# A change to a kernel

A Trainium2 kernel in raw Bass. Each change is traced through the code before it is run; then its result is given, and at the end why.

## The inputs

From the reference program:

~~~python
D_MODEL = 1024
BATCH = 1
SEQ = 512
DEPTH = 2
GRID_W = 64
CTX_LEN = 256
EPS = 1e-6
POOL_WINDOWS = (2, 4, 8, 16)
POOL_GROUPS = len(POOL_WINDOWS)
POOL_GROUP_DIM = D_MODEL // 8
POOL_WIDTH = POOL_GROUPS * POOL_GROUP_DIM
SGU_HEADS = 4
SGU_HEAD_DIM = D_MODEL // 8
SGU_WIDTH = SGU_HEADS * SGU_HEAD_DIM
CHUNK = 128
AB_IN = 2 * POOL_WIDTH + 3 * SGU_WIDTH
AB_MIX = POOL_WIDTH + SGU_WIDTH
FNET_HEADS = 4
FNET_HEAD_DIM = D_MODEL // 8
FNET_WIDTH = FNET_HEADS * FNET_HEAD_DIM
MLA_HEADS = 8
QK_NOPE = 64
QK_ROPE = 32
V_DIM = 64
Q_LORA = D_MODEL // 4
KV_LORA = D_MODEL // 8
MLA_WIDTH = MLA_HEADS * V_DIM
CD_IN = 2 * FNET_WIDTH + Q_LORA + KV_LORA + QK_ROPE + MLA_WIDTH
CD_MIX = FNET_WIDTH + MLA_WIDTH
ROPE_AXIS = QK_ROPE // 2
ROPE_BASE = 10000.0
Q_BLOCK = 128
ALPHA = (2 * DEPTH) ** 0.25
BETA = (8 * DEPTH) ** -0.25
N_EVEN = (DEPTH + 1) // 2
N_ODD = DEPTH // 2
CHUNK_2 = 64
HEAD_DIM = 64
N_HEADS_TOTAL = D_MODEL // HEAD_DIM
N_HEADS_B = N_HEADS_TOTAL // 4
def setup_inputs(seed=0):
    out = dict(first_inputs(seed))
    for name, value in second_inputs(seed + 1).items():
        if name != "x":
            out[name + "_2"] = value
    return out
def setup_inputs(seed=0):
    import zlib
    import numpy as np
    out = dict(_drawn_inputs(seed))
    spreads = {}
    factors = {'ctx': 8.0,
     'c_ctx': 5.279,
     'ab_b_mod': 8.0,
     'ab_pool_scale': 8.0,
     'ab_sgu_b': 8.0,
     'cd_b_mod': 8.0,
     'cd_q_norm': 8.0,
     'cd_kv_norm': 8.0,
     'cd_w_q_up': 6.632,
     'diff_lambda_k1_2': 8.0,
     'rel_bias_2': 2.681}
    for name, (base, spread) in spreads.items():
        noise = np.random.default_rng([zlib.crc32(name.encode()), seed]).standard_normal(out[name].shape)
        drawn = base * np.exp(spread * noise) if base else spread * noise
        out[name] = __import__('jax').numpy.asarray(drawn.astype(out[name].dtype))
    for name, factor in factors.items():
        out[name] = (out[name] * factor).astype(out[name].dtype)
    return out
~~~

## The kernel

This version passes the check below. Parts that the changes do not touch are left out, as marked.

~~~python
from contextlib import ExitStack
import math
import numpy as np
import concourse.bass as bass
from concourse import mybir
F32 = mybir.dt.float32
F32R = mybir.dt.float32r
ACT = mybir.ActivationFunctionType
ALU = mybir.AluOpType
AX = mybir.AxisListType
P = 128
D = 1024
KT = D // P
L = 512
LC = 256
LA = L + LC
NT = L // P
NC = LC // P
BANK = 512
# ... lines 20 to 23 left out
HALO = 8
FF = 2816
FT = FF // P
NOPE, ROPE, HEADS = 64, 32, 8
# ... lines 28 to 37 left out
class Engine:
    def __init__(self, sem):
        self.sem, self.count, self.queue, self.seen = sem, 0, [], {}
    def wait(self, marks):
        for sem, value in marks:
            if value > self.seen.get(id(sem), 0):
                self.seen[id(sem)] = value
                self.queue.append(lambda eng, s=sem, v=value: eng.wait_ge(s, v))
    def op(self, build, after=(), mark=True):
        self.wait(after)
        if not mark:
            self.queue.append(build)
            return None
        self.count += 1
        self.queue.append(lambda eng, b=build, s=self.sem: b(eng).then_inc(s, 1))
        return (self.sem, self.count)
    def now(self):
        return [(self.sem, self.count)] if self.count else []
class Slot:
    def __init__(self, *tiles):
        self.tiles, self.free = tiles, []
class Ring:
    def __init__(self, slots):
        self.slots, self.at = slots, 0
    def take(self):
        self.at += 1
        return self.slots[(self.at - 1) % len(self.slots)]
def build(nc, A, out):
    ctx = ExitStack()
    names = [0]
    def sem(name):
        return ctx.enter_context(nc.semaphore(name))
    def sb(scope, name, shape, dt=F32):
        names[0] += 1
        return scope.enter_context(nc.sbuf_tensor(f"{name}_{names[0]}", shape, dt))
    with ctx:
        pe, act, dve, pool = (Engine(sem(n)) for n in ("pe_done", "act_done", "dve_done", "pool_done"))
        sp = Engine(None)
        dma_sems = []
        def load(dst, src, after=(), s=None):
            if s is None:
                s = [sem(f"landed_{len(dma_sems)}"), 0]
                dma_sems.append(s)
            s[1] += 16
            sp.wait(after)
            sp.queue.append(lambda eng, s0=s[0]: eng.dma_start(dst, src).then_inc(s0, 16))
            return (s[0], s[1])
        psum = ctx.enter_context(nc.psum_tensor("psum", [P, 8 * BANK], F32))
        bank_free = {b: [] for b in range(8)}
        def bank(b, n=BANK, off=0):
            return psum[:, b * BANK + off:b * BANK + off + n]
        raw_ring = Ring([Slot(sb(ctx, "raw", [P, 2048]), [sem(f"raw_landed_{i}"), 0]) for i in range(2)])
        split_ring = Ring([Slot(sb(ctx, "w_hi", [P, 2048], F32R), sb(ctx, "w_lo", [P, 2048], F32R))
                           for _ in range(2)])
        X = sb(ctx, "X", [P, NT, D])
        cols = sb(ctx, "cols", [P, NVEC])
        ident = sb(ctx, "ident", [P, P])
        ones = sb(ctx, "ones", [P, P])
        half = sb(ctx, "minus_half", [P, 8])
        work_ring = Ring([Slot(sb(ctx, "work", [P, BANK])) for _ in range(3)])
        stat_ring = Ring([Slot(sb(ctx, "stat", [P, 32])) for _ in range(8)])
        def fence():
            marks = pe.now() + act.now() + dve.now() + pool.now()
            for e in (pe, act, dve, pool, sp):
                e.wait([m for m in marks if m[0] is not e.sem])
            for e in (act, dve, pool):
                e.wait(e.now())
            return marks
# ... lines 106 to 108 left out
        def add_cols(w, c0, n, split=True):
# ... lines 110 to 115 left out
        for c0 in range(0, 2560, CW):
            add_cols(A["ab_w_in"][0], c0, CW)
        add_down(A["ab_w_out"][0], D)
        add_down(A["ab_w_out"][0], D)
        for c0, n in ((0, 256), (256, 256), (512, 256), (768, 256), (1024, 256), (1280, 160), (1440, 256), (1696, 256)):
            add_cols(A["cd_w_in"][0], c0, n)
# ... lines 122 to 129 stand in the diff
                    for c0, n in MIX_CHUNKS:
                        add_cols(A["w_in_2"][layer], c0, n)
                    add_down(A["w_out_2"][layer], D)
                for c0 in range(0, FF, CW):
                    add_cols(A[f"ffn{f}_w_gate_2"][layer], c0, CW)
                    add_cols(A[f"ffn{f}_w_up_2"][layer], c0, CW)
# ... lines 136 to 142 left out
        def top_up():
            while len(raws) < len(plan) and (len(raws) < 2 or consumed[len(raws) - 2]):
                src, nk, n, _ = plan[len(raws)]
                slot = raw_ring.take()
                dst = slot.tiles[0][:, 0:nk * n].rearrange("p (k n) -> p k n", k=nk)
                raws.append((slot, load(dst, src, slot.free, slot.tiles[1])))
        def prepare_chunk():
# ... lines 150 to 153 left out
            _, nk, n, split = plan[i]
# ... lines 155 to 182 left out
        def next_chunk(beside=False):
            if not beside:
                release()
            if not ready_chunks:
                prepare_chunk()
            c = ready_chunks.pop(0)
            in_use.append(c)
            if not beside and not ready_chunks:
                prepare_chunk()
            return c
# ... lines 193 to 195 left out
        def take2():
            if rot.at % 2:
                rot.take()
            b = rot.take()
            rot.take()
            return b
        def mm(o, lhsT, rhs, start, stop, after=(), mark=False):
            return pe.op(lambda e: e.matmul(o, lhsT, rhs, start=start, stop=stop, skip_group_check=True), after, mark)
        def mm3(o, st_hi, st_lo, mv_hi, mv_lo, start, stop, after=(), mark=False):
# ... lines 205 to 207 left out
        def tt(eng, o, a, b, op, after=()):
            return eng.op(lambda e: e.tensor_tensor(o, a, b, op), after)
        def ts(o, a, s1, s2, op0, op1, after=()):
            if op1 is None:
                return dve.op(lambda e: e.tensor_scalar(o, a, s1, None, op0), after)
            return dve.op(lambda e: e.tensor_scalar(o, a, s1, s2, op0, op1), after)
        def stt(o, a, s, b, op0, op1, after=()):
            return dve.op(lambda e: e.scalar_tensor_tensor(out=o, in0=a, scalar=s, in1=b, op0=op0, op1=op1), after)
        def actv(o, a, func, after=(), **kw):
            return act.op(lambda e: e.activation(o, a, func, **kw), after)
        def split_pair(hi, lo, src, after):
            made_hi = actv(hi, src, ACT.Copy, after)
            made_lo = tt(dve, lo, src, hi.bitcast(F32), ALU.subtract, [made_hi] + list(after))
            return [made_hi, made_lo]
        def work(n=BANK):
            slot = work_ring.take()
            return slot, slot.tiles[0][:, 0:n]
        def stat():
            slot = stat_ring.take()
            return slot, slot.tiles[0]
        def rsqrt(o, a, n, scale, after):
            biased = ts(a, a, scale, EPS, ALU.mult, ALU.add, after)
            return tt(pool, o, a, half[:, 0:n], ALU.pow, [biased, made_half])
# ... lines 231 to 244 left out
        bank_free[0] = [cols_in]
# ... lines 246 to 286 left out
        def turn(src, dst_hi, dst_lo, off, scale, shift, after, banks=None):
            marks = []
            for h in range(2):
# ... lines 290 to 295 left out
                pv = bank(b).rearrange("p (k n) -> p k n", k=4)
# ... lines 297 to 310 left out
        def project(c, j, n, hi, lo, ranges, ready, sink, take=take1):
            for r, (off, width) in enumerate(ranges):
                b = take()
                for k in range(KT):
                    m = mm3(psum[0:n, b * BANK:b * BANK + width], c.hi[:, k, j:j + n], c.lo[:, k, j:j + n],
                            hi[:, k, off:off + width], lo[:, k, off:off + width], k == 0, k == KT - 1,
                            c.ready + list(ready) + bank_free[b], mark=k == KT - 1)
                bank_free[b] = sink(r, psum[0:n, b * BANK:b * BANK + width], m)
        def project_tokens(c, hi, lo, tiles, ready, sink, take=take1):
            for t_ in tiles:
                b = take()
                for k in range(KT):
                    m = mm3(bank(b, c.n), hi[:, k, t_ * P:(t_ + 1) * P], lo[:, k, t_ * P:(t_ + 1) * P],
                            c.hi[:, k, :], c.lo[:, k, :], k == 0, k == KT - 1,
                            c.ready + list(ready) + bank_free[b], mark=k == KT - 1)
                bank_free[b] = sink(t_, bank(b, c.n), m)
        def down(nk, hi, lo, offs, ready, sink, follow=None):
            def part(c, ch, i, off, mark):
                for h in range(2):
                    b = 2 * i + h
                    for kk in range(2):
# ... lines 332 to 338 stand in the diff
            for ch in range(chunks - 2):
                c = next_chunk()
                for i, off in enumerate(offs):
                    part(c, ch, i, off, ch < 1 or i == len(offs) - 1)
            pair = [next_chunk(), next_chunk(beside=True)]
# ... lines 344 to 375 left out
        h_hi = sb(first, "h_hi", [P, KT, LA], F32R)
        h_lo = sb(first, "h_lo", [P, KT, LA], F32R)
        CTX = sb(ctx_scope, "CTX", [P, NC, D])
        mod_scope = ExitStack()
        mod_ring = Ring([Slot(sb(mod_scope, "mod_w", [P, KT, CW]), [sem(f"mod_w_landed_{i}"), 0]) for i in range(6)])
# ... lines 381 to 388 left out
        for _ in range(6):
# ... lines 390 to 417 left out
        RANGES = ((0, L), (L, LC))
# ... lines 419 to 426 left out
        bank_free[7] = [sgu_w_ready]
# ... lines 428 to 452 left out
                def v_sink(t_, ps, m, ch=ch):
                    slot, s_ = stat()
                    for j in range(2):
                        o = 20 * j
                        a = dve.op(lambda e, j=j, o=o: e.bn_stats(s_[:, o:o + 6], ps[:, j * P:(j + 1) * P]), [m] + slot.free)
                        a = dve.op(lambda e, o=o: e.bn_aggr(s_[:, o + 6:o + 8], s_[:, o:o + 6]), [a])
                        r = rsqrt(s_[:, o + 8:o + 9], s_[:, o + 7:o + 8], 1, 1.0, [a])
                        hd = 2 * (ch - 6) + j
                        d = ts(v_norm[:, t_, hd * P:(hd + 1) * P], ps[:, j * P:(j + 1) * P], s_[:, o + 6:o + 7],
                               s_[:, o + 8:o + 9], ALU.subtract, ALU.mult, [r, a])
                    slot.free = [d]
                    v_marks.append(d)
                    return [d]
# ... lines 466 to 496 left out
        h_read = pe.now()
        mix_marks = []
# ... lines 499 to 527 left out
        rows_ready = [load(g_row[:, :], A["ab_ln_g"][0].partition_broadcast(P), pe.now() + dve.now() + act.now(), s=row_sems[0]),
                      load(b_row[:, :], A["ab_ln_b"][0].partition_broadcast(P), s=row_sems[1])]
        x_marks, c_marks = [], []
        def x_sink(i, y, m):
            done, ready = residual_layer_norm(X[:, i, :], y, gate_rows[:, 0, :], g_row[:, :], b_row[:, :], [m] + gates_ready)
# ... lines 533 to 537 left out
        def x_follow(i):
            h_ready.extend(turn(X[:, i, :], h_hi, h_lo, i * P, scale_odd[:, :, 0], mod_cd[:, 0:8, 0],
                                [x_marks[i]] + odd_ready, (2 * i, 2 * i + 1)))
        def c_follow(i):
            h_ready.extend(turn(CTX[:, i, :], h_hi, h_lo, L + i * P, scale_odd[:, :, 1], mod_cd[:, 0:8, 1],
                                [c_marks[i]] + odd_ready, (2 * i, 2 * i + 1)))
        def c_sink(i, y, m):
# ... lines 545 to 552 stand in the diff
        ctx_scope.close()
        cd = ExitStack()
        silu_dg = sb(cd, "silu_dgate", [P, 4, L])
        cqT = sb(cd, "cqT", [P, 2, L])
        ckvT = sb(cd, "ckvT", [P, LA])
        krT = sb(cd, "krT", [P, LA])
        fourier = ExitStack()
# ... lines 560 to 624 left out
        h_read = pe.now()
        mix_marks, spec_marks, cs_free = [], [], []
# ... lines 627 to 667 left out
        o_tok = sb(mla, "o_tok", [P, NT, HEADS * 64])
# ... lines 669 to 685 left out
        for t_ in range(6):
# ... lines 687 to 693 left out
        o_marks = []
        def head_tensors(hd):
            slot = head_ring.take()
            kT, qT = slot.tiles
            for off, n in RANGES:
# ... lines 699 to 701 left out
                k_up = actv(kT[0:NOPE, off:off + n], psum[0:NOPE, b * BANK:b * BANK + n], ACT.Copy, [m] + slot.free)
                bank_free[b] = [k_up]
            kr = pool.op(lambda e: e.tensor_copy(kT[NOPE:QK, :], krT[NOPE:QK, :]), [kr_ready] + lat_marks + slot.free)
            b = take1()
            for k in range(2):
                m = mm(psum[0:QK, b * BANK:(b + 1) * BANK], q_up[:, k, hd * QK:(hd + 1) * QK], cqT[:, k, :], k == 0, k == 1,
                       bank_free[b], mark=True)
            q = actv(qT[:, :], psum[0:QK, b * BANK:(b + 1) * BANK], ACT.Copy, [m] + slot.free)
# ... lines 710 to 716 stand in the diff
                heads[hd] = head_tensors(hd)
            slot, kT, qT, ready = heads[hd]
            b = take2()
            for j, (off, n) in enumerate(RANGES):
                m = mm(bank(b + j, n), qT[:, t_ * P:(t_ + 1) * P], kT[:, off:off + n], True, True, ready + bank_free[b + j], mark=True)
            if t_ == NT - 1:
                slot.free = [m]
            s = psum[:, b * BANK:b * BANK + LA]
            sslot, s_ = stat()
            mx = dve.op(lambda e: e.tensor_reduce(s_[:, 0:1], s, AX.X, ALU.max), [m] + sslot.free)
            nm = ts(s_[:, 1:2], s_[:, 0:1], -SC, None, ALU.mult, None, [mx])
            ps = p_ring.take()
# ... lines 729 to 738 stand in the diff
                m = pe.op(lambda e, k=k, bb=bb: e.transpose(bank(bb, P, (k % 4) * P), pr[:, k * P:(k + 1) * P], ident[:, :]),
# ... lines 740 to 748 stand in the diff
            b = take1()
            for k in range(6):
                m = mm(bank(b, 64), pt.tiles[0][:, k * P:(k + 1) * P], v_all[:, k, hd * 64:(hd + 1) * 64], k == 0, k == 5,
                       ready + v_marks + bank_free[b], mark=True)
            pt.free = [m]
            d = ts(o_tok[:, t_, hd * 64:(hd + 1) * 64], bank(b, 64), s_[:, 3:4], None, ALU.mult, None, [m, rc])
# ... lines 755 to 757 left out
        seq = [(hd, t_) for hd in range(HEADS) for t_ in range(NT)]
# ... lines 759 to 766 left out
        for t_ in range(NT):
# ... lines 768 to 777 left out
        fence()
        mla.close()
        cd.close()
        tail = ExitStack()
        g_row = sb(tail, "g_row", [P, D])
        b_row = sb(tail, "b_row", [P, D])
        free = pe.now() + dve.now() + act.now()
# ... lines 785 to 791 stand in the diff
        second = ExitStack()
        h_hi = sb(second, "n_hi", [P, KT, L], F32R)
        h_lo = sb(second, "n_lo", [P, KT, L], F32R)
        wide_ring = Ring([Slot(sb(second, "wide", [P, D])) for _ in range(2)])
        post_g = sb(second, "post_g", [P, D])
        post_free = fence()
        def rms_turn(g_name, layer, t_, x_ready, banks=None):
# ... lines 799 to 804 left out
            marks = turn(wide[:, :], h_hi, h_lo, t_ * P, col(g_name, 8 * layer, 8), None, [d], banks)
            ws.free = pe.now()
            return marks
        def residual_rms(weight, g_ready, x_new):
            def sink(i, y, m):
                (slot, s_), ws = stat(), wide_ring.take()
                wide = ws.tiles[0]
                sq = actv(wide[:, :], y, ACT.Square, [m] + ws.free + slot.free, accum_out=s_[:, 0:1])
                r = rsqrt(s_[:, 1:2], s_[:, 0:1], 1, 1.0 / D, [sq])
                if weight != 1.0:
                    r = ts(s_[:, 1:2], s_[:, 1:2], weight, None, ALU.mult, None, [r])
                d = stt(wide[:, :], y, s_[:, 1:2], post_g[:, :], ALU.mult, ALU.mult, [r, sq, g_ready])
                slot.free = [d]
                x_new[i] = tt(dve, X[:, i, :], X[:, i, :], wide[:, :], ALU.add, [d])
                ws.free = [x_new[i]]
                return [sq, d]
            return sink
# ... lines 822 to 826 left out
        ready = []
        for t_ in range(NT):
            ready += rms_turn("ffn1_pre_g_2", 0, t_, x_marks[t_])
        def ffn(f, layer, ready, post_free, next_g, next_layer):
            g_ready = load(post_g[:, :], A[f"ffn{f}_post_g_2"][layer].partition_broadcast(P), post_free, s=post_sem)
            scope = ExitStack()
            act_hi = sb(scope, "ff_hi", [P, FT, L], F32R)
            act_lo = sb(scope, "ff_lo", [P, FT, L], F32R)
            marks = []
            for ch in range(FF // CW):
# ... lines 837 to 846 left out
                for j in range(2):
                    def up_sink(r, ps, m, j=j, ch=ch):
                        slot, w, s_ = gates[j]
                        d = tt(dve, w, w, ps, ALU.mult, [m, s_])
                        k = 2 * ch + j
                        slot.free = split_pair(act_hi[:, k, :], act_lo[:, k, :], w, [d])
                        marks.extend(slot.free)
                        return [d]
# ... lines 855 to 861 stand in the diff
            return new, next_ready, free
        def mixing(layer, ready, post_free):
            lam_init = 0.8 - 0.6 * math.exp(-0.3 * layer)
            g_ready = load(post_g[:, :], A["mix_post_g_2"][layer].partition_broadcast(P), post_free, s=post_sem)
            sc = ExitStack()
            q_a, k_a, q_c, k_c = (sb(sc, n, [P, 3, L]) for n in ("q_a", "k_a", "q_c", "k_c"))
            q_b, k_b = (sb(sc, n, [P, 2, L]) for n in ("q_b", "k_b"))
            v_a, v_c = (sb(sc, n, [P, NT, 384]) for n in ("v_a", "v_c"))
            v_b = sb(sc, "v_b", [P, NT, 256])
            far = sb(sc, "far_bias", [P, 6])
            dist = sb(sc, "distance", [P, L])
            strict = sb(sc, "strict", [P, 2, P])
            tri = sb(sc, "suffix_tri", [P, P])
# ... lines 875 to 885 stand in the diff
                             (far[:, :], A["l_far_bias"][layer].partition_broadcast(P)),
                             (dist[:, :], A["k_distance"]), (strict[:, :, :], A["k_strict"].rearrange("s p n -> p s n")),
                             (tri[:, :], A["k_tri"]), (sub_g[:, :], A["diff_subln_g_2"][layer].partition_broadcast(P)),
                             (lam[:, 0, :], A["diff_lambda_q1_2"][layer].partition_broadcast(P)),
                             (lam[:, 1, :], A["diff_lambda_k1_2"][layer].partition_broadcast(P)),
# ... lines 891 to 897 left out
            ex = actv(lam_s[:, 2:4], lam_s[:, 0:2], ACT.Exp, [d])
            d = tt(dve, lam_s[:, 4:5], lam_s[:, 2:3], lam_s[:, 3:4], ALU.subtract, [ex])
            lam_ready = ts(lam_s[:, 5:6], lam_s[:, 4:5], -1.0, -lam_init, ALU.mult, ALU.add, [d])
            g_scaled = ts(sub_g[:, :], sub_g[:, :], 1.0 - lam_init, None, ALU.mult, None, [in_])
            marks = {n: [] for n in "abc"}
            def put(dst, name, scale):
                def sink(r, ps, m):
                    d = actv(dst, ps, ACT.Copy, [m], scale=scale)
                    marks[name].append(d)
                    return [d]
                return sink
            feature = {}
            for i in range(3):
                feature[i * P] = (q_a[:, i, :], "a", 0.125)
                feature[384 + i * P] = (k_a[:, i, :], "a", 1.0)
                feature[1920 + i * P] = (q_c[:, i, :], "c", 0.125)
                feature[2304 + i * P] = (k_c[:, i, :], "c", 1.0)
            for i in range(2):
# ... lines 916 to 945 stand in the diff
                if width > near:
                    d = ts(w[:, 0:width - near], bank(b, width - near), far[:, h:h + 1], None, ALU.add, None, [m])
# ... lines 948 to 1124 stand in the diff
            _, ready, post_free = ffn(1, layer, ready, post_free, "mix_pre_g_2", layer)
            _, ready, post_free = mixing(layer, ready, post_free)
            more = layer + 1 < DEPTH
            x_ready, ready, post_free = ffn(2, layer, ready, post_free, "ffn1_pre_g_2" if more else None, layer + 1)
        stored = [sem("stored"), 0]
        for t_ in range(NT):
            last = load(out[0, t_ * P:(t_ + 1) * P, :], X[:, t_, :], [x_ready[t_]], s=stored)
# ... lines 1132 to 1177 left out
def kernel(**inputs):
# ... lines 1179 to 1188 left out
    A = {n: nc.dram_tensor(f"in_{n}", a.shape, mybir.dt.from_np(a.dtype), kind="ExternalInput").ap()
# ... lines 1190 to 1194 left out
~~~

## The check

Each version is built for the chip and then run in the instruction-level simulator with its race detector on. The run must end, and the outputs must be finite and agree with the reference within bounds. A version can fail by a data race, a semaphore race, a deadlock, NaN or inf, wrong values, a read of memory that it has not written, or a refusal by the build. The simulator fills memory that was never written with NaN and refuses most reads of bytes that still belong to an earlier tile.

## Change 1, to the kernel above

~~~diff
--- before.py
+++ after.py
@@ -122,8 +122,8 @@
         for c0 in (0, 256):
             plan.append((A["cd_fnet_w"][0][:, c0:c0 + 256].rearrange("(k p) n -> p k n", p=P), 4, 256, True))
         add_down(A["cd_w_out"][0], D)
-        MIX_CHUNKS = [(0, 256), (256, 256), (512, 256), (768, 256), (1024, 128), (1152, 256), (1408, 256),
-                      (1664, 256), (1920, 256), (2176, 256), (2432, 256), (2688, 256), (2944, 128)]
+        MIX_CHUNKS = [(1920, 256), (2176, 256), (2432, 256), (2688, 256), (2944, 128), (0, 256), (256, 256), (512, 256),
+                      (768, 256), (1024, 128), (1152, 256), (1408, 256), (1664, 256)]
         for layer in range(DEPTH):
             for f in (1, 2):
                 if f == 2:
@@ -332,7 +332,7 @@
                         k = 2 * ch + kk
                         m = mm3(bank(b), hi[:, k, off:off + P], lo[:, k, off:off + P],
                                 c.hi[:, kk, h * BANK:(h + 1) * BANK], c.lo[:, kk, h * BANK:(h + 1) * BANK],
-                                k == 0, k == nk - 1, c.ready + list(ready) + bank_free[b],
+                                k == 0, k == nk - 1, c.ready + list(ready[i]) + bank_free[b],
                                 mark=mark and h == 1 and kk == 1)
                 return m
             chunks = nk // 2
@@ -545,8 +545,8 @@
             done, ready = residual_layer_norm(CTX[:, i, :], y, gate_rows[:, 1, :], g_row[:, :], b_row[:, :], [m] + gates_ready)
             c_marks.append(ready)
             return done
-        down(KT, h_hi, h_lo, [L + t_ * P for t_ in range(NC)], mix_marks, c_sink, c_follow)
-        down(KT, h_hi, h_lo, [t_ * P for t_ in range(NT)], mix_marks, x_sink, x_follow)
+        down(KT, h_hi, h_lo, [L + t_ * P for t_ in range(NC)], [mix_marks] * NC, c_sink, c_follow)
+        down(KT, h_hi, h_lo, [t_ * P for t_ in range(NT)], [mix_marks] * NT, x_sink, x_follow)
         gates_ready = [gate_row(0, odd_ready + x_marks, mod_cd)]
         fence()
         tail.close()
@@ -710,7 +710,6 @@
             bank_free[b] = [q]
             q = rope(qT, [q])
             return slot, kT, qT, [k_up, kr, q]
-        items = []
         heads = {}
         def mla_scores(hd, t_):
             if t_ == 0:
@@ -729,10 +728,9 @@
             pr = ps.tiles[0]
             ex = actv(pr[:, :], s, ACT.Exp, [nm] + ps.free, bias=s_[:, 1:2], scale=SC, accum_out=s_[:, 2:3])
             bank_free[b] = bank_free[b + 1] = [ex]
-            rc = dve.op(lambda e: e.reciprocal(s_[:, 3:4], s_[:, 2:3]), [ex])
-            return ps, pr, sslot, s_, ex, rc
+            return ps, pr, sslot, s_, ex
         def mla_turn(it):
-            ps, pr, sslot, s_, ex, rc = it
+            ps, pr, sslot, s_, ex = it
             b = take2()
             for k in range(6):
                 bb = b + k // 4
@@ -740,9 +738,10 @@
                           [ex] + bank_free[bb], mark=True)
             ps.free = [m]
             pt = pT_ring.take()
-            c1 = actv(pt.tiles[0][:, 0:384], psum[:, b * BANK:b * BANK + 384], ACT.Copy, [m] + pt.free)
-            c2 = dve.op(lambda e: e.tensor_copy(pt.tiles[0][:, 384:LA], psum[:, b * BANK + 384:b * BANK + LA]), [m, c1] + pt.free)
-            bank_free[b] = bank_free[b + 1] = [c1, c2]
+            c1 = actv(pt.tiles[0][:, 0:BANK], bank(b), ACT.Copy, [m] + pt.free)
+            c2 = dve.op(lambda e: e.tensor_copy(pt.tiles[0][:, BANK:LA], bank(b + 1, LA - BANK)), [m] + pt.free)
+            bank_free[b], bank_free[b + 1] = [c1], [c2]
+            rc = dve.op(lambda e: e.reciprocal(s_[:, 3:4], s_[:, 2:3]), [ex])
             return pt, [c1, c2], sslot, s_, rc
         def mla_values(it, hd, t_):
             pt, ready, sslot, s_, rc = it
@@ -785,7 +784,7 @@
         rows_ready = [load(g_row[:, :], A["cd_ln_g"][0].partition_broadcast(P), free, s=row_sems[0]),
                       load(b_row[:, :], A["cd_ln_b"][0].partition_broadcast(P), s=row_sems[1])]
         x_marks = []
-        down(KT, h_hi, h_lo, [t_ * P for t_ in range(NT)], mix_marks, x_sink)
+        down(KT, h_hi, h_lo, [t_ * P for t_ in range(NT)], [mix_marks] * NT, x_sink)
         fence()
         tail.close()
         first.close()
@@ -855,7 +854,7 @@
                     project(c, j * P, P, h_hi, h_lo, RANGES[:1], ready, up_sink)
             new = [None] * NT
             next_ready = []
-            down(FT, act_hi, act_lo, [t_ * P for t_ in range(NT)], marks, residual_rms(0.5, g_ready, new),
+            down(FT, act_hi, act_lo, [t_ * P for t_ in range(NT)], [marks] * NT, residual_rms(0.5, g_ready, new),
                  follow_with(next_g, next_layer, new, next_ready))
             free = fence()
             scope.close()
@@ -875,11 +874,16 @@
             lam = sb(sc, "lambda", [P, 4, 32])
             lam_s = sb(sc, "lambda_stats", [P, 8])
             sub_g = sb(sc, "subln_g", [P, 64])
-            soft_scope, stick_scope = ExitStack(), ExitStack()
-            bias = sb(soft_scope, "band_bias", [P, 6, 256])
-            o_tok = sb(soft_scope, "o_tok", [P, NT, 640])
-            score_ring = Ring([Slot(w.tiles[0][:, k * L:(k + 1) * L]) for k in range(2) for w in wide_ring.slots])
-            turned_ring = Ring([Slot(sb(soft_scope, "scoresT", [P, L])) for _ in range(2)])
+            bias = sb(sc, "band_bias", [P, 6, 256])
+            o_tok = sb(sc, "o_tok", [P, NT, 640])
+            squares = sb(sc, "squares", [P, 256])
+            w0, w1 = (w.tiles[0] for w in wide_ring.slots)
+            a_ring = Ring([Slot(w0[:, 0:L]), Slot(w0[:, L:D])])
+            map_rings = [Ring([Slot(w1[:, 0:L]), Slot(w1[:, L:D])]), Ring([Slot(sb(sc, "scores", [P, L]))])]
+            turned = {"a": Ring(work_ring.slots[0:2]), "b": Ring(work_ring.slots[2:3])}
+            starts = {0: 0, 1: 512, 3: 896, 2: 1024}
+            SW = 1280
+            stick_ring = Ring([Slot(sb(sc, "softplus", [P, SW]), sb(sc, "log_weights", [P, SW])) for _ in range(2)])
             clear = post_free
             consts = [sem(f"mix_consts_{layer}"), 0]
             for dst, src in ((bias[:, :, :], A["l_band_bias"][layer].rearrange("h q k -> q h k")),
@@ -916,30 +920,13 @@
                 feature[1152 + i * P] = (q_b[:, i, :], "b", 1.0)
                 feature[1408 + i * P] = (k_b[:, i, :], "b", 1.0)
             values = ((768, 1152, v_a, "a"), (1664, 1920, v_b, "b"), (2688, 3072, v_c, "c"))
-            proj_banks, soft_banks = Ring([0, 1, 2, 3]), Ring([4, 5, 6, 7])
-            def turn_probs(slot, width, t_, ready):
-                b = soft_banks.take()
-                for k in range(t_ + 1):
-                    m = pe.op(lambda e, k=k: e.transpose(bank(b, P, k * P), slot.tiles[0][:, k * P:(k + 1) * P], ident[:, :]),
-                              list(ready) + bank_free[b], mark=True)
-                slot.free = [m]
-                pt = turned_ring.take()
-                d = actv(pt.tiles[0][:, 0:width], bank(b, width), ACT.Copy, [m] + pt.free)
-                bank_free[b] = [d]
-                return pt, d
-            def apply_values(pt, d, v, c0, t_, name):
-                b = soft_banks.take()
-                for k in range(t_ + 1):
-                    m = mm(bank(b, 64), pt.tiles[0][:, k * P:(k + 1) * P], v[:, k, c0:c0 + 64], k == 0, k == t_,
-                           [d] + marks[name] + bank_free[b], mark=True)
-                pt.free = [m]
-                return b, m
+            proj_banks, soft_banks, stick_banks = Ring([0, 1]), Ring([2, 3, 4]), Ring([5, 6, 7])
             def a_scores(h, t_):
                 width, p0 = (t_ + 1) * P, 64 * (h % 2)
                 b = soft_banks.take()
                 m = mm(bank(b, width), q_a[p0:p0 + 64, h // 2, t_ * P:(t_ + 1) * P], k_a[p0:p0 + 64, h // 2, 0:width], True, True,
                        marks["a"] + bank_free[b], mark=True)
-                slot, (sslot, s_) = score_ring.take(), stat()
+                slot, (sslot, s_) = a_ring.take(), stat()
                 w = slot.tiles[0][:, 0:width]
                 near = min(width, 256)
                 d = tt(dve, w[:, width - near:width], bank(b, near, width - near), bias[:, h, 256 - near:256], ALU.add, [m, masked] + slot.free)
@@ -948,177 +935,237 @@
                 bank_free[b] = [d]
                 mx = dve.op(lambda e: e.tensor_reduce(s_[:, 0:1], w, AX.X, ALU.max, negate=True), [d] + sslot.free)
                 ex = actv(w, w, ACT.Exp, [mx], bias=s_[:, 0:1], accum_out=s_[:, 1:2])
-                rc = dve.op(lambda e: e.reciprocal(s_[:, 2:3], s_[:, 1:2]), [ex])
-                return slot, width, [ex], sslot, s_, rc
+                return slot, w, sslot, s_, ex
             def b_scores(h, t_):
                 width = (t_ + 1) * P
                 sslot, s_ = stat()
-                slope = 2.0 ** (-8.0 * (h + 1) / 4)
-                sc_ = 32 ** -0.5
-                got = []
+                slope, sc_ = 2.0 ** (-8.0 * (h + 1) / 4), 32 ** -0.5
+                maps = []
                 for mp in range(2):
                     blk = 2 * h + mp
                     p0 = 32 * (blk % 4)
                     b = soft_banks.take()
                     m = mm(bank(b, width), q_b[p0:p0 + 32, blk // 4, t_ * P:(t_ + 1) * P], k_b[p0:p0 + 32, blk // 4, 0:width], True, True,
                            marks["b"] + bank_free[b], mark=True)
-                    slot = score_ring.take()
+                    slot, o = map_rings[mp].take(), 4 * mp
                     w = slot.tiles[0][:, 0:width]
-                    o = 4 * mp
                     d = stt(w, dist[:, L - width:L], slope / sc_, bank(b, width), ALU.mult, ALU.add, [m, in_] + slot.free)
                     bank_free[b] = [d]
                     mx = dve.op(lambda e, o=o, w=w: e.tensor_reduce(s_[:, o:o + 1], w, AX.X, ALU.max), [d] + sslot.free)
                     mx = ts(s_[:, o + 1:o + 2], s_[:, o:o + 1], -sc_, None, ALU.mult, None, [mx])
                     ex = actv(w, w, ACT.Exp, [mx], bias=s_[:, o + 1:o + 2], scale=sc_, accum_out=s_[:, o + 2:o + 3])
-                    rc = dve.op(lambda e, o=o: e.reciprocal(s_[:, o + 3:o + 4], s_[:, o + 2:o + 3]), [ex])
-                    got.append((slot, w, rc, ex))
-                d = tt(dve, s_[:, 8:9], s_[:, 7:8], lam_s[:, 5:6], ALU.mult, [got[1][2], lam_ready])
-                d = ts(got[1][1], got[1][1], s_[:, 8:9], None, ALU.mult, None, [d, got[1][3]])
-                d = stt(got[0][1], got[0][1], s_[:, 3:4], got[1][1], ALU.mult, ALU.add, [d, got[0][2], got[0][3]])
-                got[1][0].free = [d]
-                sslot.free = [d]
-                return got[0][0], width, [d], sslot, s_, None
-            def finish(it2, kind, h, t_):
-                pt, d, sslot, s_, rc = it2
-                v, c0 = (v_a, h * 64) if kind == "a" else (v_b, h * 64)
-                b, m = apply_values(pt, d, v, c0, t_, kind)
-                if kind == "a":
-                    o = ts(o_tok[:, t_, c0:c0 + 64], bank(b, 64), s_[:, 2:3], None, ALU.mult, None, [m, rc])
-                    sslot.free = [o]
-                else:
-                    o = actv(o_tok[:, t_, 384 + c0:384 + c0 + 64], bank(b, 64), ACT.Copy, [m])
-                bank_free[b] = [o]
-                o_marks.append(o)
-            def soft_attention(seq, s1, s2):
-                for n in range(len(seq) + 2):
-                    if n < len(seq):
-                        kind, h, t_ = seq[n]
-                        s1[n] = (a_scores if kind == "a" else b_scores)(h, t_)
-                    if 0 <= n - 1 < len(seq):
-                        slot, width, rdy, sslot, s_, rc = s1.pop(n - 1)
-                        pt, d = turn_probs(slot, width, seq[n - 1][2], rdy)
-                        s2[n - 1] = (pt, d, sslot, s_, rc)
-                    if 0 <= n - 2 < len(seq):
-                        finish(s2.pop(n - 2), *seq[n - 2])
+                    maps.append((slot, w, ex))
+                return maps, sslot, s_
+            def b_weights(maps, sslot, s_):
+                (slot0, w0_, ex0), (slot1, w1_, ex1) = maps
+                rc = [dve.op(lambda e, o=o: e.reciprocal(s_[:, o + 3:o + 4], s_[:, o + 2:o + 3]), [ex])
+                      for o, ex in ((0, ex0), (4, ex1))]
+                d = tt(dve, s_[:, 8:9], s_[:, 7:8], lam_s[:, 5:6], ALU.mult, rc + [lam_ready])
+                d = ts(w1_, w1_, s_[:, 8:9], None, ALU.mult, None, [d, ex1])
+                d = stt(w0_, w0_, s_[:, 3:4], w1_, ALU.mult, ALU.add, rc + [d, ex0])
+                slot1.free, sslot.free = [d], [d]
+                return slot0, d
+            def turn_probs(kind, slot, t_, ready):
+                b = soft_banks.take()
+                for k in range(t_ + 1):
+                    m = pe.op(lambda e, k=k: e.transpose(bank(b, P, k * P), slot.tiles[0][:, k * P:(k + 1) * P], ident[:, :]),
+                              [ready] + bank_free[b], mark=k == t_)
+                slot.free = [m]
+                pt = turned[kind].take()
+                width = (t_ + 1) * P
+                d = actv(pt.tiles[0][:, 0:width], bank(b, width), ACT.Copy, [m] + pt.free)
+                bank_free[b] = [d]
+                return pt, d
+            def apply_values(kind, pt, ready, h, t_):
+                b = soft_banks.take()
+                v = v_a if kind == "a" else v_b
+                for k in range(t_ + 1):
+                    m = mm(bank(b, 64), pt.tiles[0][:, k * P:(k + 1) * P], v[:, k, h * 64:(h + 1) * 64], k == 0, k == t_,
+                           [ready] + marks[kind] + bank_free[b], mark=k == t_)
+                pt.free = [m]
+                return b, m
+            o_marks = [[] for _ in range(NT)]
+            def band():
+                scored, turned_ = None, None
+                for h, t_ in [(h, t_) for t_ in range(NT) for h in range(6)] + [(None, None)] * 2:
+                    if turned_:
+                        pt, d, sslot, s_, ex, h2, t2 = turned_
+                        b, m = apply_values("a", pt, d, h2, t2)
+                        rc = dve.op(lambda e, s_=s_: e.reciprocal(s_[:, 2:3], s_[:, 1:2]), [ex])
+                        o = ts(o_tok[:, t2, h2 * 64:(h2 + 1) * 64], bank(b, 64), s_[:, 2:3], None, ALU.mult, None, [m, rc])
+                        sslot.free, bank_free[b] = [o], [o]
+                        o_marks[t2].append(o)
+                        turned_ = None
+                    if scored:
+                        slot, w, sslot, s_, ex, h1, t1 = scored
+                        turned_ = turn_probs("a", slot, t1, ex) + (sslot, s_, ex, h1, t1)
+                        scored = None
+                    if h is not None:
+                        scored = a_scores(h, t_) + (h, t_)
                     yield
-            mix_marks, o_marks = [], []
-            steps_a = soft_attention([("a", h, t_) for t_ in range(NT) for h in range(6)], {}, {})
-            steps_b = soft_attention([("b", h, t_) for t_ in range(NT) for h in range(4)], {}, {})
-            def attend(c0, steps):
-                for _ in range(steps):
-                    if c0 >= 1152 and next(steps_a, "over") != "over":
-                        continue
-                    if c0 >= 1920:
-                        next(steps_b, None)
-            for c0, n in MIX_CHUNKS:
-                c = next_chunk()
-                v = [x for x in values if x[0] <= c0 < x[1]]
-                if v:
-                    lo_, _, dst, name = v[0]
-                    def v_sink(t_, ps, m):
-                        d = actv(dst[:, t_, c0 - lo_:c0 - lo_ + n], ps, ACT.Copy, [m])
-                        marks[name].append(d)
-                        return [d]
-                    for t_ in range(NT):
-                        project_tokens(c, h_hi, h_lo, [t_], ready, v_sink, proj_banks.take)
-                        attend(c0, 2)
-                else:
-                    for j in range(n // P):
-                        project(c, j * P, P, h_hi, h_lo, RANGES[:1], ready, put(*feature[c0 + j * P]), proj_banks.take)
-                        attend(c0, 3)
-            h_read = pe.now()
-            for _ in steps_a:
-                pass
-            for _ in steps_b:
-                pass
-            for t_ in range(NT):
-                slot, w = work(256)
-                sslot, s_ = stat()
-                ob = o_tok[:, t_, 384:640]
-                d = tt(dve, w, ob, ob, ALU.mult, o_marks + slot.free + sslot.free)
-                d = dve.op(lambda e, s_=s_, w=w: e.tensor_reduce(s_[:, 0:4], w.rearrange("p (h c) -> p h c", h=4), AX.X, ALU.add), [d])
-                slot.free = [d]
-                r = rsqrt(s_[:, 4:8], s_[:, 0:4], 4, 1.0 / 64, [d])
-                ov = ob.rearrange("p (h c) -> p h c", h=4)
-                d = tt(dve, ov, ov, s_[:, 4:8].unsqueeze(2).broadcast_to([P, 4, 64]), ALU.mult, [r])
-                sslot.free = [d]
-                d = tt(dve, ov, ov, sub_g[:, :].unsqueeze(1).broadcast_to([P, 4, 64]), ALU.mult, [d, g_scaled])
-                b = take2()
-                for k in range(5):
-                    bb = b + k // 4
-                    m = pe.op(lambda e, k=k, bb=bb, t_=t_: e.transpose(bank(bb, P, (k % 4) * P), o_tok[:, t_, k * P:(k + 1) * P], ident[:, :]),
-                              [d] + o_marks + bank_free[bb], mark=True)
-                pv = psum[:, b * BANK:b * BANK + 640].rearrange("p (k n) -> p k n", k=5)
-                sp_ = split_pair(h_hi[:, 0:5, t_ * P:(t_ + 1) * P], h_lo[:, 0:5, t_ * P:(t_ + 1) * P], pv, [m] + h_read)
-                bank_free[b] = bank_free[b + 1] = sp_
-                mix_marks += sp_
-            fence()
-            soft_scope.close()
-            starts = {0: 0, 1: 512, 3: 896, 2: 1024}
-            SW = 1280
-            stick_ring = Ring([Slot(sb(stick_scope, "softplus", [P, SW]), sb(stick_scope, "log_weights", [P, SW])) for _ in range(2)])
-            sum_banks = Ring([6, 7])
+            def differential():
+                scored, turned_ = None, None
+                for h, t_ in [(h, t_) for t_ in range(NT) for h in range(4)] + [(None, None)] * 2:
+                    if turned_:
+                        pt, d, h2, t2 = turned_
+                        b, m = apply_values("b", pt, d, h2, t2)
+                        o = actv(o_tok[:, t2, 384 + h2 * 64:384 + (h2 + 1) * 64], bank(b, 64), ACT.Copy, [m])
+                        bank_free[b] = [o]
+                        o_marks[t2].append(o)
+                        turned_ = None
+                    if scored:
+                        maps, sslot, s_, h1, t1 = scored
+                        slot, d = b_weights(maps, sslot, s_)
+                        turned_ = turn_probs("b", slot, t1, d) + (h1, t1)
+                        scored = None
+                    if h is not None:
+                        scored = b_scores(h, t_) + (h, t_)
+                    yield
             def stick_scores(h):
-                p0, z0 = 64 * (h % 2), 3 * (h % 2)
+                p0 = 64 * (h % 2)
                 slot = stick_ring.take()
                 soft, z = slot.tiles
-                for kt in range(NT):
-                    o = z0 * BANK + starts[kt]
-                    width = L - kt * P
-                    m = mm(psum[:, o:o + width], k_c[p0:p0 + 64, h // 2, kt * P:(kt + 1) * P], q_c[p0:p0 + 64, h // 2, kt * P:L],
-                           True, True, marks["c"] + bank_free[z0] + bank_free[z0 + 1] + bank_free[z0 + 2], mark=True)
-                zp = psum[:, z0 * BANK:z0 * BANK + SW]
-                zc = actv(z[:, :], zp, ACT.Copy, [m] + slot.free)
-                bank_free[z0] = bank_free[z0 + 1] = bank_free[z0 + 2] = [zc]
-                a_ = actv(soft[:, :], z[:, :], ACT.Abs, [zc])
+                copied = []
+                for tiles, o, n in (((0,), 0, 512), ((1, 3), 512, 512), ((2,), 1024, 256)):
+                    b = stick_banks.take()
+                    for kt in tiles:
+                        m = mm(bank(b, L - kt * P, starts[kt] - o), k_c[p0:p0 + 64, h // 2, kt * P:(kt + 1) * P], q_c[p0:p0 + 64, h // 2, kt * P:L],
+                               True, True, marks["c"] + bank_free[b], mark=True)
+                    zc = actv(z[:, o:o + n], bank(b, n), ACT.Copy, [m] + slot.free)
+                    bank_free[b] = [zc]
+                    copied.append(zc)
+                a_ = actv(soft[:, :], z[:, :], ACT.Abs, copied + slot.free)
                 a_ = actv(soft[:, :], soft[:, :], ACT.Exp, [a_], scale=-1.0)
                 a_ = actv(soft[:, :], soft[:, :], ACT.Ln, [a_], bias=1.0)
-                d = stt(soft[:, :], z[:, :], 0.0, soft[:, :], ALU.max, ALU.add, [a_, zc])
+                return slot, a_
+            def stick_mask(slot, a_):
+                soft, z = slot.tiles
+                d = stt(soft[:, :], z[:, :], 0.0, soft[:, :], ALU.max, ALU.add, [a_])
                 for kt in range(NT):
                     o = starts[kt]
                     dm = tt(dve, soft[:, o:o + P], soft[:, o:o + P], strict[:, 0, :], ALU.mult, [d, in_])
                     da = tt(dve, z[:, o:o + P], z[:, o:o + P], strict[:, 1, :], ALU.add, [d])
-                return slot, [dm, da]
-            def stick_weights(slot, sp_ready):
+                return [dm, da]
+            def stick_sums(slot, kt, ready):
                 soft, z = slot.tiles
-                for kt in range(NT):
-                    width, o = L - kt * P, starts[kt]
-                    b = sum_banks.take()
-                    m = mm(bank(b, width), tri[:, :], soft[:, o:o + width], True, kt == 3, sp_ready + bank_free[b], mark=True)
-                    for k2 in range(kt + 1, NT):
-                        w2, o2 = L - k2 * P, starts[k2]
-                        m = mm(bank(b, w2, (k2 - kt) * P), ones[:, :], soft[:, o2:o2 + w2], False, k2 == 3, mark=True)
-                    d = tt(dve, z[:, o:o + width], z[:, o:o + width], bank(b, width), ALU.subtract, [m] + sp_ready)
-                    bank_free[b] = [d]
-                return actv(z[:, :], z[:, :], ACT.Exp, [d])
+                width, o = L - kt * P, starts[kt]
+                b = stick_banks.take()
+                m = mm(bank(b, width), tri[:, :], soft[:, o:o + width], True, kt == 3, ready + bank_free[b], mark=True)
+                for k2 in range(kt + 1, NT):
+                    w2, o2 = L - k2 * P, starts[k2]
+                    m = mm(bank(b, w2, (k2 - kt) * P), ones[:, :], soft[:, o2:o2 + w2], False, k2 == 3, mark=True)
+                d = tt(dve, z[:, o:o + width], z[:, o:o + width], bank(b, width), ALU.subtract, [m] + ready)
+                bank_free[b] = [d]
+                return d
             def stick_values(h, slot, w_ready):
-                p0, b = 64 * (h % 2), sum_banks.take()
+                p0, b = 64 * (h % 2), stick_banks.take()
                 z = slot.tiles[1]
                 for kt in range(NT):
                     width, o = L - kt * P, starts[kt]
                     m = mm(psum[p0:p0 + 64, b * BANK + kt * P:(b + 1) * BANK], v_c[:, kt, h * 64:(h + 1) * 64], z[:, o:o + width],
                            kt == 0, kt == 3, [w_ready] + marks["c"] + bank_free[b], mark=True)
                 slot.free = [m]
-                po = psum[p0:p0 + 64, b * BANK:(b + 1) * BANK]
-                k = 5 + h // 2
-                sp_ = split_pair(h_hi[p0:p0 + 64, k, :], h_lo[p0:p0 + 64, k, :], po, [m] + h_read)
-                bank_free[b] = sp_
-                mix_marks.extend(sp_)
-            scored = stick_scores(0)
-            weighted = None
-            for h in range(6):
-                following = stick_scores(h + 1) if h < 5 else None
-                w_ready = stick_weights(*scored)
-                stick_values(h, scored[0], w_ready)
-                scored = following
-            for w in wide_ring.slots:
-                w.free = pe.now() + dve.now()
+                d = actv(q_c[p0:p0 + 64, h // 2, :], psum[p0:p0 + 64, b * BANK:(b + 1) * BANK], ACT.Copy, [m])
+                bank_free[b] = [d]
+                return d
+            stick_marks = []
+            def stick():
+                slot, a_ = stick_scores(0)
+                yield
+                masked_ = stick_mask(slot, a_)
+                yield
+                for h in range(6):
+                    following = None
+                    for kt in range(NT):
+                        d = stick_sums(slot, kt, masked_)
+                        if kt == 0 and h < 5:
+                            following = stick_scores(h + 1)
+                        yield
+                    w_ready = actv(slot.tiles[1][:, :], slot.tiles[1][:, :], ACT.Exp, [d])
+                    if following:
+                        next_mask = stick_mask(*following)
+                    yield
+                    stick_marks.append(stick_values(h, slot, w_ready))
+                    if following:
+                        slot, masked_ = following[0], next_mask
+                    yield
+            def projection():
+                for c0, n in MIX_CHUNKS:
+                    c = next_chunk()
+                    v = [x for x in values if x[0] <= c0 < x[1]]
+                    if v:
+                        lo_, _, dst, name = v[0]
+                        def v_sink(t_, ps, m, dst=dst, name=name, at_=c0 - lo_, n=n):
+                            d = actv(dst[:, t_, at_:at_ + n], ps, ACT.Copy, [m])
+                            marks[name].append(d)
+                            return [d]
+                        for t_ in range(NT):
+                            project_tokens(c, h_hi, h_lo, [t_], ready, v_sink, proj_banks.take)
+                            if t_ % 2:
+                                yield c0
+                    else:
+                        for j in range(n // P):
+                            project(c, j * P, P, h_hi, h_lo, RANGES[:1], ready, put(*feature[c0 + j * P]), proj_banks.take)
+                            yield c0
+            tile_marks = [[] for _ in range(NT)]
+            def assemble():
+                for t_ in range(NT):
+                    while len(o_marks[t_]) < 10:
+                        yield
+                    sslot, s_ = stat()
+                    ob = o_tok[:, t_, 384:640]
+                    d = tt(dve, squares[:, :], ob, ob, ALU.mult, o_marks[t_] + sslot.free)
+                    d = dve.op(lambda e, s_=s_: e.tensor_reduce(s_[:, 0:4], squares[:, :].rearrange("p (h c) -> p h c", h=4), AX.X, ALU.add), [d])
+                    r = rsqrt(s_[:, 4:8], s_[:, 0:4], 4, 1.0 / 64, [d])
+                    yield
+                    ov = ob.rearrange("p (h c) -> p h c", h=4)
+                    d = tt(dve, ov, ov, s_[:, 4:8].unsqueeze(2).broadcast_to([P, 4, 64]), ALU.mult, [r])
+                    sslot.free = [d]
+                    d = tt(dve, ov, ov, sub_g[:, :].unsqueeze(1).broadcast_to([P, 4, 64]), ALU.mult, [d, g_scaled])
+                    for k0, k1 in ((0, 3), (3, 5)):
+                        b, n = soft_banks.take(), k1 - k0
+                        for k in range(k0, k1):
+                            m = pe.op(lambda e, k=k, b=b, t_=t_, k0=k0: e.transpose(bank(b, P, (k - k0) * P), o_tok[:, t_, k * P:(k + 1) * P], ident[:, :]),
+                                      o_marks[t_] + bank_free[b] + ([d] if k0 else []), mark=True)
+                        pv = bank(b, n * P).rearrange("p (k n) -> p k n", k=n)
+                        bank_free[b] = split_pair(h_hi[:, k0:k1, t_ * P:(t_ + 1) * P], h_lo[:, k0:k1, t_ * P:(t_ + 1) * P], pv, [m] + h_read)
+                        tile_marks[t_] += bank_free[b]
+            projecting, streams, passed = projection(), [], set()
+            turns = {"c": (stick(), 1), "a": (band(), 2), "b": (differential(), 1)}
+            last_chunk = {"c": 0, "a": 1152, "b": None}
+            while True:
+                c0 = next(projecting, None)
+                for kind in "cab":
+                    if kind not in passed and c0 == last_chunk[kind]:
+                        passed.add(kind)
+                        streams.append(turns[kind])
+                if c0 is None:
+                    break
+                for stream, steps in streams:
+                    for _ in range(steps):
+                        next(stream, None)
+            h_read = pe.now()
+            assembling = assemble()
+            live = [s_ for s_, _ in streams for _ in range(1)]
+            stick_split = False
+            while live:
+                live = [s_ for s_ in live if next(s_, "over") != "over"]
+                if len(stick_marks) == 6 and not stick_split:
+                    stick_split = True
+                    for i in range(3):
+                        got = split_pair(h_hi[:, 5 + i, :], h_lo[:, 5 + i, :], q_c[:, i, :], stick_marks + h_read)
+                        for tm in tile_marks:
+                            tm.extend(got)
+                next(assembling, None)
+            for _ in assembling:
+                pass
+            for w in wide_ring.slots + work_ring.slots:
+                w.free = pe.now() + dve.now() + act.now()
             new = [None] * NT
             next_ready = []
-            down(KT, h_hi, h_lo, [t_ * P for t_ in range(NT)], mix_marks, residual_rms(1.0, g_ready, new),
+            down(KT, h_hi, h_lo, [t_ * P for t_ in range(NT)], tile_marks, residual_rms(1.0, g_ready, new),
                  follow_with("ffn2_pre_g_2", layer, new, next_ready))
             free = fence()
-            stick_scope.close()
             sc.close()
             return new, next_ready, free
         for layer in range(DEPTH):
~~~

### Trace

1. Hunks in order.
 - `MIX_CHUNKS` now puts the c columns (1920 to 3071) first.
 - `down` indexes `ready[i]`; the five callers pass a list of lists.
 - `mla_scores` loses `rc`; `mla_turn` gains it and splits the PSUM evacuation at column 512.
 - `mixing` merges `soft_scope` and `stick_scope` into `sc`, adds `squares` and `scores`, keeps the other score tiles on `wide_ring` storage and puts the turned tiles on `work_ring` storage.
 - PSUM rings become [0,1], [2,3,4], [5,6,7]. Attention becomes the generators `band`, `differential`, `stick`, `assemble` beside `projection`. Stick outputs go through `q_c` before the split into `h_hi`/`h_lo`.

2. Chunk order. The plan and `projection()` both walk `MIX_CHUNKS`, so weights and indices agree. Chunk 2176 holds `q_c` block 2 and, at 2304, `k_c` block 0; 2688 and 2944 fill `v_c`. `last_chunk["c"] = 0`, so `stick` starts after every c mark exists. `band` starts at 1152, after 768 and 1024 filled `v_a`. `differential` joins at `None`, before the `break`. No marks list is read half full.

3. `down`. `part(c, ch, i, off, mark)` has `i` as token index; the lists have NC or NT entries. `[mix_marks] * NT` shares one finished list. Lines 344 to 375 are left out, but `part` carries the wait.

4. `mla_turn`. Transposes k=0..3 go to bank b, 4 and 5 to b+1 (`bb = b + k // 4`). `c1` reads all of bank b on ScalarE, `c2` reads 256 columns of b+1 on VectorE. Does losing `c1` from `c2`'s waits expose a bank collision? The Trainium skill says collisions are per bank and quadrant; the banks now differ, and `bank_free[b], bank_free[b + 1] = [c1], [c2]` keeps each reader. `pt` columns 0:512 and 512:768 are disjoint. `rc` waits `[ex]`, which wrote `s_[:, 2:3]`, and `mla_values` still waits `rc`.

5. Space in `mixing`, bytes per partition.
 - Fixed: raw 16384, split 32768, X 16384, ident and ones 1024, half 32, work 6144, stat 1024: 73760, plus `cols` at 4·NVEC.
 - `second`: h pair 32768, wide 8192, post_g 4096: 45056. Together 118816.
 - `sc`: q/k a and c 24576, q/k b 8192, v_a and v_c 12288, v_b 4096, far 24, dist 2048, strict 1024, tri 512, lam 512, lam_s 32, sub_g 256: 53560. Then bias 6144, o_tok 10240, squares 1024, scores 2048, stick 20480: 93496.
 - Total 212312 plus `cols`. The Trainium skill's SBUF page gives about 208 KiB usable, about 212,800. That leaves about 500 bytes, or about 130 columns less any rounding. NVEC is left out. The named vectors (two 24-column modulation biases, three 16-column pre-norm gains, two conditioning vectors, small norms) suggest roughly 125, which would fit narrowly. This stays open as a tight place, not a shown fault.

6. Storage reuse. `a_ring` and `map_rings[0]` are fresh Slots with empty `free` over wide tiles. Who last touched those tiles? `ffn`, which ends in `free = fence()`, making every engine wait for the others. `work_ring` slots keep their own `free`. On exit all five slots get PE, DVE and ACT marks. The new `sc` tiles also lie behind that fence.

7. `band`, trips 0, 1, 2. Trip 0 scores into a slot 0. Trip 1 runs `turn_probs` on it (sets `slot.free`), then scores slot 1. Trip 2 applies values for 0 (sets `pt.free`), turns 1, scores slot 0 again with its `free` set. Two `(None, None)` trips drain tiles 22 and 23. Tuples have 7 and 7 fields, matching the unpacking. `differential` has 5 and 4; its single `scores` slot is freed by `slot1.free` in `b_weights` before the next `b_scores`, and its single turned slot is applied before the next turn.

8. Stat ring, 8 slots. A band slot is taken at trip n and freed first thing at n+2. In the final loop at most five other takes intervene (one b and one assemble in round n; a, b and assemble in n+1). No wrap reaches a slot whose `free` is unset.

9. PSUM. Each `take` in the soft, stick and proj rings is followed by setting `bank_free[b]` before another take from that ring; `apply_values` leaves it to its caller, which sets it next. Each ring owns its banks, so interleaved streams on different rings never share an accumulation group. In `stick_scores`, tiles 1 and 3 share a bank at columns 0:384 and 384:512. The second start clears bits, not data, and neither group accumulates further.

10. `stick`. `stick_scores(h+1)` at kt=0 takes the other slot, whose `free` is the `stick_values(h-1)` matmul, already emitted. The three copies cover z columns 0:512, 512:1024, 1024:1280, so Abs over all 1280 reads written data. `stick_mask` waits the Ln. The Exp waits the last subtract on VectorE's FIFO. Does writing `q_c` destroy a query still needed? Head h overwrites only its own 64 partitions of block h//2, and the copy waits a matmul later on PE than head h's scores; the tensor-engine page states that MATMULs complete in program order.

11. `stick` has 2+36 yields. During projection it gets 6 (columns 0 to 767), 4 (v_a), 4, and 2 (v_b): 16 steps. So it is live in the final loop, the sixth mark is met there, and `stick_split` runs. `tile_marks` gets those splits for all four tiles. `h_read = pe.now()` precedes every write to `h_hi`.

12. `assemble`. It waits for ten marks per tile, 6 a plus 4 b. `squares` is rewritten only after `rsqrt`'s DVE step waited its reduce. Transposes 0..2 read columns 0:384, untouched by the normalization; 3 and 4 add `[d]`. `split_pair` orders the ACT and DVE reads of the bank by `made_hi`. Generator lambdas bind `s_`, `k`, `b`, `t_`, `k0` as defaults, so deferred emission sees the right values.

13. Deadlock. Every wait names a mark already emitted, and each queue is emitted in one global order, so no cycle can form.

14. Operands. GpSimd still touches only `s_` and `half`; PSUM writes stay on PE; DVE instructions take at most one PSUM input, and their SBUF tensors start at partition 0.

15. Weighing. No ordering or value fault follows from the printed lines. The riskiest access is the `q_c` overwrite, closed by `[m]` of `stick_values`. The real exposure is the space sum of step 5, where a few hundred bytes depend on NVEC. The forecast is a pass, with a build refusal for space as the main alternative.

Verdict before the run: it passes the check (chance of passing: 73 in 100).

### Result

The version passed the check.

## Why change 1 passed

A near version failed with a data race:

~~~text
PsumBankConflict: PSUM bank conflict (core 0): DVE READ(psum) and the earlier PE WRITE(psum) both use PSUM bank 2, partitions 0-31, and nothing orders them: the earlier instruction is PE instruction #5814 and engine DVE is only synchronized with PE instructions through #5811.
Prior Instruction I-7031 :  PE Matmult out=[dt.float32@psum_set+1408:[[4096, 128], [1, 128]]] in=[dt.float32@ident_9_set:[[128, 128], [1, 128]], dt.float32@o_tok_100_set+256:[[2560, 128], [1, 128]]] start_tensor_calc=True stop_tensor_calc=True is_transpose=True tile_size=(128, 128) tile_position=(0, 0)  update:S[pe_done]++1
[cut]
~~~

From that version to this one:

~~~diff
--- before.py
+++ after.py
@@ -1126,5 +1126,5 @@
                         b, n = soft_banks.take(), k1 - k0
                         for k in range(k0, k1):
-                            m = pe.op(lambda e, k=k, b=b, t_=t_: e.transpose(bank(b, P, (k - k0) * P), o_tok[:, t_, k * P:(k + 1) * P], ident[:, :]),
+                            m = pe.op(lambda e, k=k, b=b, t_=t_, k0=k0: e.transpose(bank(b, P, (k - k0) * P), o_tok[:, t_, k * P:(k + 1) * P], ident[:, :]),
                                       o_marks[t_] + bank_free[b] + ([d] if k0 else []), mark=True)
                         pv = bank(b, n * P).rearrange("p (k n) -> p k n", k=n)
~~~

The easiest place to break is the pair of loops in `assemble`. `Engine.op` only appends each lambda to a queue, and the lambda runs later; Python then looks up any name that is not bound as a default. The transposes write `bank(b, P, (k - k0) * P)`, and `k0` changes between `(0, 3)` and `(3, 5)`. `k0=k0` in the lambda fixes the value at emission. This rule comes from the code.

The near version lacks only that binding, so by the time the queue ran `k0` was 3 for both groups. The message shows it: `o_tok_100_set+256` is k = 2, and `psum_set+1408` is 2·512 + 384, in bank 2. With k0 = 3 the offset is −128, and 1408 + 128 = 1536 makes b = 3. The intended address was 1536 + 256 = 1792. The waits came from `bank_free[b]` for bank 3, so nothing ordered this write against the DVE read of bank 2, another bank of `soft_banks`. The message is cut, and the part shown does not print that DVE instruction.

With `k0=k0`, columns 0, 128 and 256 of the taken bank are written, and the `bank_free[b]` waits cover that bank.

On a chip. No chip run of this version is shown, and a pass in the simulator leaves that open.

The trace in hindsight. Step 12 decided it: it lists `k0` among the names bound as defaults, which is exactly the near version's difference, though it does not work out the stray bank.

Step 14 is false where it says "GpSimd still touches only `s_` and `half`": `kr = pool.op(lambda e: e.tensor_copy(kT[NOPE:QK, :], krT[NOPE:QK, :])` also runs on that engine. Nothing depended on it.

Step 5's sum recounts to 212312 bytes, about 500 below the usable space of about 212,800. Its column count for `cols` was a guess, since NVEC is left out; the pass settles that the build found space. Step 3 rested partly on left-out lines of `down`. Step 11's 16 steps and 38 yields recount correctly.

To carry over. When instructions are queued as lambdas inside loops of a generator, check that every loop variable in the body is bound as a default, offsets such as `k0` included. A late value can move a PSUM write into a bank whose waits were never taken.
